# A change to a kernel

A Trainium2 kernel in raw Bass. Each change is traced through the code before it is run; then its result is given, and at the end why.

## The inputs

From the reference program:

~~~python
D_MODEL = 1024
BATCH = 1
SEQ = 512
DEPTH = 1
MIX_WIDTH = D_MODEL
DA_HEADS = 4
DA_QK_DIM = 64
DA_V_DIM = 2 * DA_QK_DIM
DA_WIDTH = DA_HEADS * DA_V_DIM
RET_HEADS = 4
RET_QK_DIM = 64
RET_V_DIM = 2 * RET_QK_DIM
RET_WIDTH = RET_HEADS * RET_V_DIM
Q_BLOCK = 128
RET_CHUNK = 128
EPS = 1e-6
DA_Q_COLS = DA_HEADS * 2 * DA_QK_DIM
DA_K_COLS = DA_HEADS * 2 * DA_QK_DIM
DA_V_COLS = DA_WIDTH
DA_G_COLS = DA_WIDTH
RET_Q_COLS = RET_HEADS * RET_QK_DIM
RET_K_COLS = RET_HEADS * RET_QK_DIM
RET_V_COLS = RET_WIDTH
RET_G_COLS = RET_WIDTH
IN_WIDTH = DA_Q_COLS + DA_K_COLS + DA_V_COLS + DA_G_COLS + RET_Q_COLS + RET_K_COLS + RET_V_COLS + RET_G_COLS
CONV_WIDTH = D_MODEL
CONV_K = 3
N_Q_HEADS = 16
N_KV_HEADS = 4
HEAD_DIM = 64
ATTN_WIDTH = N_Q_HEADS * HEAD_DIM
KV_WIDTH = N_KV_HEADS * HEAD_DIM
WINDOW = 128
BLOCK = 128
N_BRANCHES = 2
NEG_INF = -1e30
IN_COLS = sum(IN_SIZES)
SPLIT_POINTS = tuple(int(c) for c in np.cumsum(IN_SIZES)[:-1])
_drawn_inputs = setup_inputs
def setup_inputs(seed=0):
    out = dict(first_inputs(seed))
    for name, value in second_inputs(seed + 1).items():
        if name != "x":
            out[name + "_2"] = value
    return out
def setup_inputs(seed=0):
    import zlib
    import numpy as np
    out = dict(_drawn_inputs(seed))
    spreads = {}
    factors = {'norm_w': 3.102,
     'q_norm_w': 8.0,
     'k_norm_w': 8.0,
     'lambda_q1': 64.0,
     'lambda_q2': 3.71,
     'lambda_k2': 5.695,
     'subln_w': 8.0,
     'q_norm_g_2': 39.417,
     'k_norm_g_2': 33.595,
     'sinks_2': 64.0,
     'gate_b_2': 64.0,
     'norm_g_2': 3.589}
    for name, (base, spread) in spreads.items():
        noise = np.random.default_rng([zlib.crc32(name.encode()), seed]).standard_normal(out[name].shape)
        drawn = base * np.exp(spread * noise) if base else spread * noise
        out[name] = __import__('jax').numpy.asarray(drawn.astype(out[name].dtype))
    for name, factor in factors.items():
        out[name] = (out[name] * factor).astype(out[name].dtype)
    return out
~~~

## The kernel

This version passes the check below. Parts that the changes do not touch are left out, as marked.

~~~python
from contextlib import ExitStack
import concourse.bass as bass
from concourse import mybir
F32 = mybir.dt.float32
F32R = mybir.dt.float32r
I32 = mybir.dt.int32
ALU = mybir.AluOpType
ACT = mybir.ActivationFunctionType
AXX = mybir.AxisListType.X
P = 128
S = 512
ST = S // P
D = 1024
KC = D // P
EPS = 1e-6
LAMBDA_INIT = 0.8 - 0.6
HD = 64
QK_SCALE = HD ** -0.5
DA_HEADS = 4
RET_HEADS = 4
KV_HEADS = 4
GROUP = 4
TAB = (2 * ST - 1) * P
CENTRE = (ST - 1) * P
BIG = 1e30
R_GATE = 3 * KC
R_KW = R_GATE + 2 * KC
ROWS = R_KW + 5
SLOTS = 4
SPLIT_AHEAD = 3
RSQRT_SEED = 0x5F3759DF
NAT, TRA = "natural", "transposed"
(U_K, U_Q, U_V, U_RQK, U_RV, U_GA, U_GR, U_O0, U_O1, U_KV, U_Q20, U_Q21, U_Z0, U_Z1) = range(14)
U_CONV = 14
U_COUT = U_CONV + KC
UNITS = U_COUT + KC // 4
AOUT = 4 * U_COUT
OUT_PIECES = 7 * 2
COUT = AOUT + OUT_PIECES
GATES = 4 * UNITS + OUT_PIECES
(A11, A12, A22, S1, S2, S3, S4) = range(7)
LEFT = [(0, 0, 0), (0, 4, 0), (0, 4, 256), (1, 4, 256), (1, 0, 0), (1, 0, 256), (1, 4, 0)]
ORIGINAL = {A11: (0, 0), A12: (1, 0), S4: (1, 1)}
SUM = {S1: 0, S2: 1, S3: 2, A22: 3}
GATE_ORDER = [A11, A12, S2, S1, S4, S3, A22]
OUT_ORDER = [A11, A12, A22, S2, S1, S4, S3]
GROUPS = 4
ATTENDED = 3
PAIRS = KC // 2
PRODUCTS = 7 * PAIRS
FINAL = GATES + PRODUCTS
PIECES = FINAL + 2 * len(LEFT)
RING = 2 * SLOTS
EARLY = 2
BANK_OF = [0, 2, 1, 3, 0, 1, 2]
ADDS = [1, 1, 1, 0, 4, 3, 1]
COMBINED = {A11: 0, A12: 1, S2: 2, S1: 3, S4: 4, S3: 6, A22: 7}
LEAD = 5
SX_AT = [(1, 1), (0, 0), (0, 1), (1, 0)]
ROUNDED_BY_ACT = GATES + EARLY + SLOTS
ROUND_AT = {n: max(n - GATES - LEAD, (n - ROUNDED_BY_ACT) // 2 + 1) for n in range(ROUNDED_BY_ACT, PIECES)}
LOW_BY_DMA = []
ROUNDED_AT = {n: [n + SPLIT_AHEAD] for n in range(GATES - SPLIT_AHEAD)}
ROUNDED_AT.update({GATES - 3: [GATES, GATES + 1], GATES - 2: [GATES + 2], GATES - 1: [GATES + 3], GATES: [GATES + 4, GATES + 5]})
COPY_AT = range(4 * U_RQK, 4 * U_O0)
GROUP_ORDER = [ATTENDED, 0, 1, 2]
GATHER_ORDER = [(g, step) for pair in ((ATTENDED, 0), (1, 2))
                for g, step in ((pair[0], 0), (pair[0], 1), (pair[1], 0), (pair[1], 1),
                                (pair[0], 2), (pair[1], 2), (pair[0], 3), (pair[1], 3))]
SUM_AT = range(4 * U_Z0 + 3, 4 * U_Z0 + 3 + 2 * len(GATHER_ORDER), 2)
def unit_piece(n):
    return divmod(n if n < AOUT else n - OUT_PIECES, 4)
def lows_split(n):
    return sum(m not in LOW_BY_DMA for m in range(n + 1))
def slot_of(n):
    if n < GATES:
        return n % SLOTS
    if n < GATES + EARLY:
        return RING + n - GATES
    i = (n - GATES - EARLY) % RING
    return i if i >= SLOTS else (i + GATES) % SLOTS
def landings(n):
    return sum((2 if GATES <= m < FINAL else 1) * (slot_of(m) == slot_of(n)) for m in range(n + 1))
def added(product, s, i=0):
    return 2 * sum(ADDS[:product]) + s * ADDS[product] + i + 1
CV, CB, CC, CZ, Q2, K2, Z2, G2 = 0, 1024, 2048, 3072, 4096, 5120, 5632, 6656
def unit_columns(u):
    if u < U_CONV:
        return [
            (NAT, [("w_in", 512)]), (NAT, [("w_in", 0)]), (NAT, [("w_in", 1024)]),
            (NAT, [("w_in", 2048)]), (NAT, [("w_in", 2560)]),
            (TRA, [("w_in", 1536 + P * j) for j in range(4)]), (TRA, [("w_in", 3072 + P * j) for j in range(4)]),
            (NAT, [("w_out", 0)]), (NAT, [("w_out", 512)]),
            (NAT, [("w_in_2", K2)]), (NAT, [("w_in_2", Q2)]), (NAT, [("w_in_2", Q2 + 512)]),
            (TRA, [("w_in_2", Z2 + P * j) for j in range(4)]),
            (TRA, [("w_in_2", Z2 + 512 + P * j) for j in range(4)])][u]
    if u < U_COUT:
        t = u - U_CONV
        return TRA, [("w_in_2", c + P * t) for c in (CV, CC, CB, CZ)]
    return TRA, [("w_conv_out_2", P * (4 * (u - U_COUT) + j)) for j in range(4)]
UNIT = [unit_columns(u) for u in range(UNITS)]
NATURAL_BEFORE = [sum(UNIT[v][0] == NAT for v in range(u)) for u in range(UNITS)]
DA_STEPS = DA_HEADS * ST
WIN_STEPS = ST * KV_HEADS
DA_FIRST = 4 * U_RQK
RET_FIRST = DA_STEPS + 4
RET_NORMS = (RET_FIRST + 3, RET_FIRST + 5, RET_FIRST + 9, RET_FIRST + 11)
WIN_FIRST = 4 * U_Z0 + 5
X_AGAIN_AT = range(4 * U_O0 + 3, 4 * U_O0 + 7)
SO_SUM_AT = (AOUT - 4, AOUT - 3, AOUT - 3, AOUT - 2)
SO_HI_AT = ((AOUT - 1, 0), (AOUT - 1, 1), (AOUT, 0), (AOUT, 1))
SO_LOW_AT = ((AOUT, 0), (AOUT, 1), (AOUT + 1, 1), (AOUT + 2, 1))
XS_HOOKS = (7, 7, 8, 9)
XD_HOOKS = (10, 11, 12, 13, 14, 15, 16, 18)
TURNS = [("KT", U_Q, 0, 3), ("QT", U_V, 0, 4), ("KT2", U_Q20, 0, 3), ("QT2", U_Q21, 0, 3), ("QT2", U_Z0, 4, 4)]
def steps_after(n, half):
    out = []
    i = 2 * n + half
    if i == 0:
        out.append(("XT", 2))
    if 0 <= i < 5:
        out.append(("XT", 3 + i))
    i = 2 * (n - 4 * U_O1 - 1) + half
    if 0 <= i < 4:
        out.append(("XT", KC + i))
    i = 2 * (n - 4 * U_KV) + half - 1
    if 0 <= i < 4:
        out.append(("XT", KC + 4 + i))
    for b, unit in enumerate((U_K, U_KV)):
        i = 2 * (n - 4 * unit) + half
        if i == (2, 4)[b]:
            out.append(("RS_X", b))
        if i == 6 and b == 0:
            out.append(("RS_ROW", b))
    if (n, half) == (2, 1):
        out.append(("ROWS", 0))
    if (n, half) == (2, 1):
        out.append(("PARAMS", 0))
    i = 2 * (n - 4 * U_GA) + half
    if 2 <= i < 2 + 2 * KC and i % 2 == 0:
        out.append(("GATE", i // 2 - 1))
    for kind, unit, first, later in TURNS:
        j = 2 * (n - 4 * unit) + half - later
        if 0 <= j < 4:
            out.append((kind, first + j))
    i = 2 * (n - 4 * U_KV) + half
    out += [("XS", s) for s in range(ST) if XS_HOOKS[s] == i]
    if i in XD_HOOKS:
        out.append(("XD", XD_HOOKS.index(i)))
    if (n, half) == (4 * U_RQK + 1, 0):
        out.append(("DECAYS", 0))
    if half == 0 and 4 * U_RQK + 2 <= n < 4 * U_RQK + 2 + RET_HEADS:
        out.append(("DMAT", n - 4 * U_RQK - 2))
    g = 2 * (n - DA_FIRST) + half
    if 3 <= g < DA_STEPS + 3:
        out.append(("AV", g - 3))
    if 2 <= g < DA_STEPS + 2:
        out.append(("TW", g - 2))
    if 0 <= g < DA_STEPS:
        out.append(("S", g))
    if 1 <= g < DA_STEPS + 1:
        out.append(("W", g - 1))
    if 3 <= g < DA_STEPS + 3 and g % ST == (ST - 1 + 3) % ST:
        out.append(("AN", (g - 3) // ST))
    out += [("ON", h) for h in range(DA_HEADS) if g == DA_STEPS + 3 + h // 2]
    if g in (10, 11):
        out.append(("RN", g - 10))
    x = 2 * (g - DA_STEPS - 1)
    if 0 <= x < 4:
        out += [("RT", x), ("RT", x + 1)]
    h, odd = divmod(g - RET_FIRST, 2)
    if not odd:
        if 0 <= h < RET_HEADS:
            out += [("KV", h), ("RS", h)]
        if 1 <= h < RET_HEADS + 1:
            out.append(("RA", h - 1))
    finals = {21: 0, 22: 1, 23: 2, 25: 3, 27: 4, 29: 5, 32: 6, 34: 7}
    if g in finals:
        out.append(("F", finals[g]))
    if g - 1 in finals:
        out.append(("FL", finals[g - 1]))
    if g in RET_NORMS:
        out.append(("RB", RET_NORMS.index(g)))
    k, phase = divmod(2 * (n - WIN_FIRST) + half, 3)
    if phase == 0:
        if 0 <= k < WIN_STEPS:
            out.append(("S2", k))
        if 2 <= k < WIN_STEPS + 2:
            out += [("AV2", k - 2), ("AG", k - 2)]
    elif phase == 1:
        if 1 <= k < WIN_STEPS + 1:
            out.append(("TP", k - 1))
        if 0 <= k < WIN_STEPS:
            out.append(("W2", k))
    i = 2 * (n - WIN_FIRST) + half - 3 * (WIN_STEPS + 2)
    if 0 <= i < KC:
        out.append(("OS", i))
    return out
def tiles_wait(n, half):
    k, phase = divmod(2 * (n - WIN_FIRST) + half, 3)
    return half == 1 and 0 <= k < WIN_STEPS + 2 and phase in (0, 1)
def splits_wait(n, half):
    k, phase = divmod(2 * (n - WIN_FIRST) + half, 3)
    return half == 1 and 0 <= k < WIN_STEPS + 2 and phase == 2
STEPS = {(n, half): steps_after(n, half) for n in range(PIECES) for half in range(2)}
BANK_T_USERS = ("KT", "QT", "TW", "F", "KT2", "QT2", "TP")
T_USE = {}
for _n in range(PIECES):
    for _half in range(2):
        for _step in STEPS[(_n, _half)]:
            if _step[0] in BANK_T_USERS:
                T_USE[_step] = len(T_USE)
def tiles_done(n, half):
    u, q = unit_piece(n)
    if n >= GATES or AOUT <= n < COUT:
        return []
    if UNIT[u][0] == TRA:
        return [(u, q)] if half == 1 else []
    return [(u, 2 * half), (u, 2 * half + 1)] if q == 3 else []
def build(nc, a):
    with ExitStack() as ctx:
        def sb(name, shape, dt=F32, stack=ctx):
            return stack.enter_context(nc.sbuf_tensor(name, shape, dt))
        def sem(name):
            return ctx.enter_context(nc.semaphore(name))
# ... lines 226 to 374 left out
        def quarter(t, row, col):
            return t[:, 4 * col:4 * col + 4, row * 256:row * 256 + 256]
        BANK_ORDER = (0, 2, 1, 3)
        def left_of(hi, lo, s_hi, s_lo, product):
            source, chunk, token = LEFT[product]
            return [t[:, chunk:chunk + 4, token:token + 256] for t in ((hi, lo), (s_hi, s_lo))[source]]
        def sum_of_attended(product):
            place = {S2: 0, S1: 1, S4: 2}
            if product == S3:
                return [quarter(t, 1, 0) for t in (o2_hi, o2_lo)]
            return [t[:, 4 * place[product]:4 * place[product] + 4, :] for t in (so_hi, so_lo)]
        def left_of_attended(product):
            source, chunk, token = LEFT[product]
            if source:
                return sum_of_attended(product)
            return [t[:, chunk:chunk + 4, token:token + 256] for t in (o2_hi, o2_lo)]
        def pair_of(t, c, r):
            return t[:].rearrange("p (h k) s -> p k h s", h=2)[:, c, :, r * 256:r * 256 + 256]
        def w_block(group, row, col):
            w, c = (("w_in_2", G2), ("w_in_2", G2 + D), ("w_out_2", 0), ("w_attn_out_2", 0))[group]
            return a[w][0, 512 * row:512 * row + 512, c + 512 * col:c + 512 * col + 512]
        def right_of(group, product):
            if product in ORIGINAL:
                return w_block(group, *ORIGINAL[product])
            return w_sums[4 * group + SUM[product]]
        def ring(n):
            slot = slot_of(n)
            raw, hi, lo = ((w_raw, w_hi, w_lo), (w_raw2, w_hi2, w_lo2), (w_raw3, w_hi3, w_lo3))[slot // SLOTS]
            return [t[:, slot % SLOTS, :] for t in (raw, hi, lo)]
        def ring_parts(n, i):
            t = ring(n)[i]
            if AOUT <= n < COUT:
                return [t.rearrange("p (k c) -> p k c", k=4)]
            if n >= FINAL:
                return [t.rearrange("p (k c) -> p k c", k=2)]
            return [t[:, 512 * g:512 * g + 512].rearrange("p (k c) -> p k c", k=4) for g in range(2)]
        def sources(n):
            if n < COUT:
                pair, i = divmod(n - AOUT, 7)
                return [right_of(ATTENDED, OUT_ORDER[i])[:, 256 * pair:256 * pair + 256].rearrange("(k p) c -> p k c", p=P)]
            if n >= FINAL:
                product, h = divmod(n - FINAL, 2)
                return [right_of(2, product)[256 * h:256 * h + 256, :].rearrange("(k p) c -> p k c", p=P)]
            c, i = divmod(n - GATES, 7)
            return [right_of(g, GATE_ORDER[i])[:, c * P:(c + 1) * P].rearrange("(k p) c -> p k c", p=P) for g in range(2)]
        def wait_room(eng, n):
            if n >= GATES + EARLY + RING:
                eng.wait_ge(piece_done, n - RING + 1)
            elif n >= ROUNDED_BY_ACT:
                eng.wait_ge(piece_done, GATES)
            elif n >= GATES + EARLY:
                eng.wait_ge(piece_done, n - EARLY - SLOTS + 1)
            elif n >= GATES:
                eng.wait_ge(piece_done, COUT)
            elif n >= SLOTS:
                eng.wait_ge(piece_done, n - SLOTS + 1)
        def q2(h):
            if h < 8:
                return q2_stack[:, h, :].rearrange("p (s q) -> p s q", s=ST)
            return (yc_hi if h < 12 else yc_lo)[:, 2:2 + ST, (h % 4) * P:(h % 4 + 1) * P]
        def halves(c):
            return (slice(0, HD), slice(HD, P))[::1 - 2 * c]
        def two_keys(block):
            return score[:].rearrange("p b (h k) -> p h b k", h=2)[:, :, :, block * P:(block + 1) * P]
        def own_scores(rows_):
            return rows_.rearrange("p (h b) k -> p h b k", h=2)
        stage2 = prob2[:].rearrange("p a b s -> p (a b s)").rearrange("p (t s) -> p t s", t=4)
        proj = ctx.enter_context(nc.psum_tensor("proj", [P, SLOTS, S], F32))
        score = ctx.enter_context(nc.psum_tensor("score", [P, 2, S], F32))
        bank_t = ctx.enter_context(nc.psum_tensor("bank_t", [P, S], F32))
        bank_o = ctx.enter_context(nc.psum_tensor("bank_o", [P, S], F32))
        def o2_heads(rows_, odd):
            return bank_o[rows_, :].rearrange("p (c odd q) -> p c odd q", c=2, odd=2)[:, :, odd, :]
# ... lines 448 to 481 left out
        decay_arg = sem("decay_arg"); decay_done = sem("decay_done")
        ret_scaled = sem("ret_scaled"); q_decayed = sem("q_decayed"); halves_set = sem("halves_set")
        rt_done = sem("rt_done"); rt_free = sem("rt_free")
        kr_done = sem("kr_done"); kr_free = sem("kr_free")
        gates_done = sem("gates_done")
# ... lines 487 to 509 left out
        sums_of_w = nc.dram_tensor("w_sums", [512, 4 * GROUPS * 512], F32, kind="Internal").ap()
        w_sums = [sums_of_w[:, 512 * i:512 * i + 512] for i in range(4 * GROUPS)]
        def wait_tile(eng, u, j):
            if UNIT[u][0] == NAT and j < 3:
                eng.wait_ge(natural_done, 3 * NATURAL_BEFORE[u] + j + 1)
            else:
                eng.wait_ge(piece_done, 4 * u + j + 1 + (OUT_PIECES if u >= U_COUT else 0))
        def wait_evacuated(eng, u, j):
            eng.wait_ge(evacuated[j], u + 1)
        def wait_block(eng, product, s):
            if s == 0:
                eng.wait_ge(first_tile, product + 1)
            else:
                eng.wait_ge(piece_done, FINAL + 2 * product + 2)
        def bank(u, j):
            return proj[:, j, :]
# ... lines 526 to 530 left out
        def out_bank(x):
            return gate_banks[(x + SLOTS) % 8]
        def raw_sum(product):
            return quarter(gT2, *{S1: (1, 1), S3: (1, 0), S2: (0, 0), S4: (0, 1)}[product])
        N_PARAMS = 18
        block = ctx.enter_context(nc.Block())
        @block.sync
        def _(sp):
# ... lines 539 to 576 left out
            def copy_block(i):
                group, t = GROUP_ORDER[i // 4], i % 4
                sp.dma_start(w_sums[4 * group + t], w_block(group, *((0, 0), (1, 1), (1, 1), (1, 0))[t])).then_inc(w_copied[group], 16)
            def load_x_again(i):
                if i == 0:
                    sp.wait_ge(av_done, DA_STEPS + RET_HEADS)
                h, pair = divmod(i, 2)
                tiles, columns = slice(2 * pair, 2 * pair + 2), slice(512 * h, 512 * h + 512)
                sp.dma_start(x1[:, tiles, columns],
                             a["x"][0, 256 * pair:256 * pair + 256, columns].rearrange("(t p) d -> p t d", p=P)).then_inc(x_again[h], 16)
# ... lines 587 to 614 left out
            def prepare_mask():
                pool.wait_ge(piece_done, 4 * U_KV)
                pool.memset(mask[:], 0.0).then_inc(pool_chain, 1)
                pool.wait_ge(pool_chain, 2)
                pool.affine_select(out=mask[:], in_=mask[:], compare_op=ALU.is_ge, fill=BIG, base=P,
                                   pattern=[[-1, 2 * P]], channel_multiplier=1).then_inc(pool_chain, 1)
                pool.wait_ge(pool_chain, 3)
                pool.affine_select(out=mask[:], in_=mask[:], compare_op=ALU.is_ge, fill=BIG, base=-1,
                                   pattern=[[1, 2 * P]], channel_multiplier=-1).then_inc(setup_mask, 1)
            def round_piece(n):
                raw, hi, _ = ring(n)
                pool.wait_ge(raw_landed[slot_of(n)], 16 * landings(n))
                wait_room(pool, n)
                pool.tensor_scalar(hi, raw, 1.0, 1.0, ALU.mult, ALU.mult).then_inc(hi_done, 1)
# ... lines 629 to 643 left out
            def gather(i):
                group, step = GATHER_ORDER[i]
                t = (0, 2, 1, 3)[step]
                if step == 0:
                    pool.wait_ge(w_copied[group], 16 * 4)
                if step >= 2:
                    pool.wait_ge(w_gathered[group], 16 * step)
                source = (w_block(group, 0, 1), w_sums[4 * group], w_block(group, 0, 1), w_sums[4 * group + 1])[t]
                pool.dma_start(w_sums[4 * group + t], source, accum_op=ALU.add).then_inc(w_gathered[group], 16)
# ... lines 653 to 666 left out
            def gather_low(n):
                i = LOW_BY_DMA.index(n)
                pool.wait_ge(minus_done, i + 1)
                for part_of_low, source in zip(ring_parts(n, 2), sources(n)):
                    pool.dma_start(part_of_low, source, accum_op=ALU.add).then_inc(low_landed[i], 16)
# ... lines 672 to 698 left out
        def _(act):
# ... lines 700 to 702 left out
            def done(ins):
                chain[0] += 1
                ins.then_inc(act_chain, 1)
                act.wait_ge(act_chain, chain[0])
            def take_xt(m):
                b, c = divmod(m, KC)
                act.wait_ge(xt_done, m + 1)
                if m == KC + 4:
                    act.wait_ge(ssq_done, 3 * ST)
                act.activation(x_raw[b][0][:, c, :], xt_banks[c % 4], ACT.Copy, scale=norm_cols[:, m:m + 1]).then_inc(xt_hi_done, 1)
            def row_squares(s):
                act.wait_ge(x_first, 16)
                for i in range(4):
                    act.wait_ge(x_landed[i], 16)
                act.activation(sq_x[:, s, :], x_in[:, s, :], ACT.Square, accum_out=ssq[:, s:s + 1]).then_inc(ssq_done, 1)
# ... lines 718 to 723 left out
            def square(dst, src, buffers=1):
                if squares[0] >= buffers:
                    act.wait_ge(sq_used, squares[0] - buffers + 1)
                act.activation(dst, src, ACT.Square).then_inc(sq_done, 1)
                squares[0] += 1
            def distance_table(h):
                act.activation(table[:, h % 2, :], diff[:], ACT.Abs, scale=2.0 ** (-8.0 * (h + 1) / DA_HEADS)).then_inc(distance_done, 1)
            def round_out(n):
                raw, hi, _ = ring(n)
                act.wait_ge(raw_landed[slot_of(n)], 16 * landings(n))
                wait_room(act, n)
                act.activation(hi, raw, ACT.Copy).then_inc(out_hi_done, 1)
            def round_block(n):
                raw, hi, _ = ring(n)
                act.wait_ge(raw_landed[slot_of(n)], 16 * landings(n))
                wait_room(act, n)
                act.activation(hi, raw, ACT.Copy).then_inc(block_hi_done, 1)
                if n in LOW_BY_DMA:
                    act.wait_ge(block_hi_done, n - ROUNDED_BY_ACT + 1)
                    act.activation(ring(n)[2], hi.bitcast(F32), ACT.Copy, scale=-1.0).then_inc(minus_done, 1)
            def take_first(c):
                act.wait_ge(out_combined, OUT_PIECES)
                if c:
                    act.wait_ge(combined, 7 * (c - 1) + COMBINED[S2])
                act.wait_ge(piece_done, GATES + 7 * c + 1)
                act.activation(u_sum, gate_banks[7 * c % 8], ACT.Copy).then_inc(u_copied, 1)
            def take_first_out(pair):
                act.wait_ge(yc_done, KC)
                if pair:
                    act.wait_ge(out_combined, COMBINED[S2])
                act.wait_ge(piece_done, AOUT + 7 * pair + 1)
                act.activation(u_sum, out_bank(7 * pair), ACT.Copy).then_inc(out_first, 1)
            def take_tanh(c, r):
                act.wait_ge(combined, 7 * c + COMBINED[(S4, A22)[r]])
                for h in range(2):
                    for g in range(2):
                        t = KC * g + c + 4 * h
                        x = logit[:, r, h, g, :]
                        last = act.activation(x, x, ACT.Tanh, bias=half_b[:, t:t + 1], scale=0.5 - h)
                last.then_inc(logits_done, 1)
            def round_merged(c, r):
                act.wait_ge(gated, 6 * c + 3 * r + 3)
                act.activation(pair_of(m_hi, c, r)[:, r:2, :], pair_of(part, c, r)[:, r:2, :], ACT.Copy).then_inc(m_hi_done, 1)
# ... lines 767 to 790 left out
            def take_low(m):
                act.wait_ge(av2_done, m + 1)
                if m:
                    act.wait_ge(o2_gated, m)
                for odd in range(2):
                    act.activation(o2_sum[odd * HD:(odd + 1) * HD, :, :], o2_heads(slice(HD, P), odd), ACT.Copy).then_inc(o2_low, 1)
            def take_retention(m):
                act.wait_ge(rt_done, m + 1)
                if m == 0:
                    act.wait_ge(halves_set, 4)
                if m == 2:
                    act.wait_ge(av_done, DA_STEPS)
                if m < 2:
                    for c in range(2):
                        last = act.activation(rk_own[:, 2 * m + c, :], score[:, m % 2, :], ACT.Copy, scale=half_of[:, c:c + 1])
                else:
                    last = act.activation(rqT[:, m - 2, :], score[:, m % 2, :], ACT.Copy)
                last.then_inc(rt_free, 1)
            for n in range(PIECES):
                for half in range(2):
                    for kind, m in STEPS[(n, half)]:
                        if kind == "RT":
                            take_retention(m)
                    for u, j in tiles_done(n, half):
# ... lines 815 to 900 left out
                    for kind, m in STEPS[(n, half)]:
# ... lines 902 to 940 left out
                        elif kind == "S":
                            act.wait_ge(neg_max, m + 1)
                            for mp in range(2):
                                act.activation(prob[:, m % 2, mp, :], prob[:, m % 2, mp, :], ACT.Exp,
                                               bias=neg_mx[:, m % 2, mp:mp + 1],
                                               accum_out=den[:, m % 2, mp:mp + 1]).then_inc(exp_done, 1)
                            if m % ST == 0 and ST <= m < DA_STEPS - ST:
                                distance_table(m // ST + 1)
                        elif kind == "RA" or kind == "AV" and m % ST == ST - 1:
                            h = m // ST if kind == "AV" else DA_HEADS + m
                            act.wait_ge(av_done, m + 1 if kind == "AV" else DA_STEPS + m + 1)
                            if h >= 4:
                                act.wait_ge(t_done, T_USE[("F", h - 4)] + 1)
# ... lines 954 to 1016 left out
        def _(dve):
            chain = [0]
            def done(ins):
                chain[0] += 1
                ins.then_inc(dve_chain, 1)
                dve.wait_ge(dve_chain, chain[0])
            def rsqrt(n, width):
                v, y, t = rs_v[:, 0:n], rs_y[:, 0:n], rs_t[:, 0:n]
                done(dve.tensor_scalar(v, v, 1.0 / width, EPS, ALU.mult, ALU.add))
                done(dve.tensor_scalar(t.bitcast(I32), v.bitcast(I32), 1, None, ALU.logical_shift_right))
                done(dve.tensor_scalar(y.bitcast(I32), t.bitcast(I32), -1.0, float(RSQRT_SEED), ALU.mult, ALU.add))
                for _ in range(3):
                    done(dve.scalar_tensor_tensor(out=t, in0=y, scalar=-0.5, in1=y, op0=ALU.mult, op1=ALU.mult))
                    done(dve.tensor_tensor(t, t, v, ALU.mult))
                    done(dve.scalar_tensor_tensor(out=y, in0=t, scalar=1.5, in1=y, op0=ALU.add, op1=ALU.mult))
            def take_xt_low(m):
                b, c = divmod(m, KC)
                dve.wait_ge(xt_hi_done, m + 1)
                dve.scalar_tensor_tensor(out=x_raw[b][1][:, c, :], in0=xt_banks[c % 4], scalar=norm_cols[:, m:m + 1],
                                         in1=x_raw[b][0][:, c, :].bitcast(F32), op0=ALU.mult, op1=ALU.subtract).then_inc(xt_split, 1)
            def split_piece(n):
                if AOUT <= n < COUT:
                    dve.wait_ge(out_hi_done, n - AOUT + 1)
                elif n < ROUNDED_BY_ACT:
                    dve.wait_ge(hi_done, n + 1 - (OUT_PIECES if n >= COUT else 0))
                else:
                    dve.wait_ge(block_hi_done, n - ROUNDED_BY_ACT + 1)
                raw, hi, lo = ring(n)
                dve.tensor_tensor(lo, raw, hi.bitcast(F32), ALU.subtract).then_inc(w_split, 1)
# ... lines 1046 to 1056 left out
            def prepare_columns():
                dve.wait_ge(params, 16 * N_PARAMS)
                dve.wait_ge(rows_turned, 1)
                done(dve.tensor_copy(cols[:], score[:, 0, 0:ROWS]))
                done(dve.tensor_tensor_reduce(lam_j[:], lam_v[:, 0, :], lam_v[:, 2, :], 1.0, 0.0, ALU.mult, ALU.add, lam_s[:, 0:1]))
                dve.tensor_tensor_reduce(lam_j[:], lam_v[:, 1, :], lam_v[:, 3, :], 1.0, 0.0, ALU.mult, ALU.add,
                                         lam_s[:, 1:2]).then_inc(lam_sum, 1)
                dve.tensor_scalar(qws[:], qw, QK_SCALE, None, ALU.mult).then_inc(weights_ready, 1)
# ... lines 1065 to 1086 left out
            def prepare_distances():
                dve.wait_ge(setup, 2)
                dve.tensor_copy(diff[:], table[:, 0, :].bitcast(I32)).then_inc(diff_done, 1)
# ... lines 1090 to 1106 left out
            def prepare_matrix(h):
                near = diff[:, CENTRE:CENTRE + P]
                for c in range(2):
                    dve.tensor_scalar(decays[:, c, h, :], decays[:, c, RET_HEADS - 1, :], log_g[:, 4 * c + h:4 * c + h + 1], None, ALU.mult)
                done(dve.tensor_scalar(dmat[:, h, :], near, neg_log_b[:, h:h + 1], None, ALU.mult))
                dve.scalar_tensor_tensor(out=dmat[:, h, :], in0=near, scalar=log_g[:, h:h + 1], in1=dmat[:, h, :],
                                         op0=ALU.mult, op1=ALU.min).then_inc(decay_arg, 1)
            sums = [0]
            def head_sums(dst, buf, heads):
                sums[0] += 1
                dve.wait_ge(sq_done, sums[0])
                dve.tensor_reduce(dst, buf.rearrange("p (h d) -> p h d", h=heads), AXX, ALU.add).then_inc(sq_used, 1)
            tanhs = [KC]
            def split_convolved(t):
                done(dve.tensor_copy(yc_hi[:, t, :], acc[:]))
                dve.tensor_tensor(yc_lo[:, t, :], acc[:], yc_hi[:, t, :].bitcast(F32), ALU.subtract).then_inc(yc_done, 1)
# ... lines 1123 to 1196 left out
            def attended_low(i):
                product = (S2, S1, S4, S3)[i]
                dve.wait_ge(so_summed, (3, 1, 4, 2)[i])
                dve.wait_ge(so_hi_done, i + 1)
                hi, lo = sum_of_attended(product)
                dve.tensor_tensor(lo, raw_sum(product), hi.bitcast(F32), ALU.subtract).then_inc(so_split, 1)
# ... lines 1203 to 1208 left out
                def out(r, h):
                    return y_b[:, 4 * h + 2 * pair:4 * h + 2 * pair + 2, 256 * r:256 * r + 256]
# ... lines 1211 to 1232 left out
                def add(out, one, other, op):
                    dve.tensor_tensor(out, one, other, op).then_inc(sx_summed, 1)
                    sx_count[0] += 1
                    dve.wait_ge(sx_summed, sx_count[0])
                def minus(out, one, other):
                    dve.scalar_tensor_tensor(out=out, in0=one, scalar=-1.0, in1=other, op0=ALU.mult, op1=ALU.subtract).then_inc(sx_summed, 1)
                    sx_count[0] += 1
                    dve.wait_ge(sx_summed, sx_count[0])
# ... lines 1241 to 1257 left out
            def input_low(q):
                dve.wait_ge(sx_hi_done, q + 1)
                dve.tensor_tensor(quarter(sx_lo, *SX_AT[q]), quarter(sx, *SX_AT[q]), quarter(sx_hi, *SX_AT[q]).bitcast(F32),
                                  ALU.subtract).then_inc(sx_split, 1)
# ... lines 1262 to 1288 left out
            def gate(c, r):
                ta, tb = (logit[:, r, :, g, :] for g in range(2))
                merged_here = pair_of(part, c, r)
                dve.wait_ge(logits_done, 2 * c + r + 1)
                dve.scalar_tensor_tensor(out=merged_here, in0=ta, scalar=1.0, in1=merged_here, op0=ALU.add, op1=ALU.mult).then_inc(gated, 1)
                dve.scalar_tensor_tensor(out=tb, in0=tb, scalar=1.0, in1=pair_of(y_b, c, r), op0=ALU.add, op1=ALU.mult).then_inc(gated, 1)
                dve.wait_ge(gated, 6 * c + 3 * r + 2)
                dve.tensor_tensor(merged_here, tb, merged_here, ALU.add).then_inc(gated, 1)
            def merged_low(c, r):
                dve.wait_ge(m_hi_done, 2 * c + r + 1)
                hi, lo, raw = (pair_of(t, c, r)[:, r:2, :] for t in (m_hi, m_lo, part))
                dve.tensor_tensor(lo, raw, hi.bitcast(F32), ALU.subtract).then_inc(merged, 1)
# ... lines 1301 to 1320 left out
            def left_sums(c):
                m11, m21, m12, m22 = (part[:, t, r * 256:r * 256 + 256] for t in (c, c + 4) for r in range(2))
                dve.wait_ge(merged, 2 * c + 2)
                done(dve.tensor_tensor(m22, m22, m21, ALU.subtract))
                done(dve.tensor_tensor(m21, m11, m21, ALU.subtract))
                done(dve.scalar_tensor_tensor(out=m11, in0=m22, scalar=-1.0, in1=m11, op0=ALU.mult, op1=ALU.subtract))
                dve.scalar_tensor_tensor(out=m12, in0=m12, scalar=-1.0, in1=m11, op0=ALU.mult, op1=ALU.subtract).then_inc(s_summed, 1)
            def left_lows(c):
                for i, t in enumerate((c, c + 4)):
                    dve.wait_ge(s_hi_done, 2 * c + i + 1)
                    last = dve.tensor_tensor(s_lo[:, t, :], part[:, t, :], s_hi[:, t, :].bitcast(F32), ALU.subtract)
                last.then_inc(s_split, 1)
# ... lines 1333 to 1339 left out
                def add(i, out, one, other, op=ALU.add):
                    if added(product, s, i) > 1:
                        dve.wait_ge(x_added, added(product, s, i) - 1)
                    dve.tensor_tensor(out, one, other, op).then_inc(x_added, 1)
# ... lines 1344 to 1363 left out
            def take_steps(n, half):
                for kind, m in STEPS[(n, half)]:
# ... lines 1366 to 1402 left out
                    elif kind == "KT2":
                        dve.wait_ge(qk2_hi_done, m + 1)
                        dve.scalar_tensor_tensor(out=k2_lo[:, m, :], in0=bank_t[:], scalar=k2w, in1=k2_hi[:, m, :].bitcast(F32),
                                                 op0=ALU.mult, op1=ALU.subtract).then_inc(t_free, 1)
                    elif kind == "QT2":
                        for c in range(2):
                            here, there = halves(c)
                            dve.wait_ge(qk2_hi_done, KV_HEADS + 2 * m + c + 1)
                            low = dve.scalar_tensor_tensor(out=q2(2 * m + c)[there, :, :], in0=bank_t[here, :].rearrange("p (s q) -> p s q", s=ST),
                                                           scalar=q2ws[here, :], in1=q2(2 * m + c)[here, :, :].bitcast(F32),
                                                           op0=ALU.mult, op1=ALU.subtract)
                        low.then_inc(t_free, 1)
                    elif kind == "XD":
                        dve.wait_ge(xd_hi_done, m + 1)
                        dve.scalar_tensor_tensor(out=xt_lo[:, m, :], in0=xd_banks[m % 3], scalar=norm_cols[:, KC + m:KC + m + 1],
                                                 in1=xt_hi[:, m, :].bitcast(F32), op0=ALU.mult, op1=ALU.subtract).then_inc(xt_scaled, 1)
                    elif kind == "GATE":
                        dve.wait_ge(th_done, m + 1)
                        dve.scalar_tensor_tensor(out=gT[:, m, :], in0=th[:], scalar=1.0, in1=gT[:, m, :],
                                                 op0=ALU.add, op1=ALU.mult).then_inc(gates_done, 1)
                    elif kind == "S":
                        h, i = divmod(m, ST)
                        sl = m % 2
                        if i == 0:
                            dve.wait_ge(distance_done, h + 1)
                        dve.wait_ge(scores_done, m + 1)
                        if m >= 2:
                            dve.wait_ge(t_done, T_USE[("TW", m - 2)] + 1)
                        for mp in range(2):
                            dve.tensor_tensor_reduce(prob[:, sl, mp, :], score[:, mp, :], table[:, h % 2, CENTRE - i * P:CENTRE - i * P + S],
                                                     1.0, -3e38, ALU.subtract, ALU.max, mx[:, sl, mp:mp + 1]).then_inc(score_read, 1)
                        dve.wait_ge(score_read, 2 * m + 2)
                        dve.tensor_scalar(neg_mx[:, sl, :], mx[:, sl, :], -1.0, None, ALU.mult).then_inc(neg_max, 1)
                    elif kind == "W":
                        sl = m % 2
                        if m >= 8 and m % ST == 0:
                            dve.wait_ge(o_free, m // ST - 1)
                        dve.wait_ge(exp_done, 2 * m + 2)
                        done(dve.reciprocal(rec[:, m % 8, :], den[:, sl, :]))
                        done(dve.scalar_tensor_tensor(out=lam_rec[:, sl, :], in0=rec[:, m % 8, 1:2], scalar=den[:, sl, 0:1], in1=neg_lam[:],
                                                      op0=ALU.mult, op1=ALU.mult))
                        dve.scalar_tensor_tensor(out=prob[:, sl, 0, :], in0=prob[:, sl, 1, :], scalar=lam_rec[:, sl, 0:1],
                                                 in1=prob[:, sl, 0, :], op0=ALU.mult, op1=ALU.add).then_inc(weight_done, 1)
                    elif kind == "RN":
                        dve.wait_ge(decay_done, 1)
                        if m == 0:
                            for j in range(ST):
                                wait_evacuated(dve, U_RQK, j)
                        dve.tensor_tensor(k_decay[:, :, :, m, :], rqk[:, :, 256:512].rearrange("p s (h d) -> p s h d", h=RET_HEADS),
                                          ret_c[:, m, :].unsqueeze(1).unsqueeze(3).broadcast_to([P, ST, RET_HEADS, HD]),
                                          ALU.mult).then_inc(ret_scaled, 1)
                    elif kind == "RT" and m >= 2:
                        if m == 2:
                            dve.wait_ge(decay_done, 3)
                        dve.wait_ge(rt_done, m + 1)
                        for c in range(2):
                            here, h = slice(c * HD, (c + 1) * HD), 2 * (m - 2) + c
                            for d in range(2):
                                last = dve.tensor_tensor(q_decT[d * HD:(d + 1) * HD, h, :].rearrange("p (s q) -> p s q", s=ST),
                                                         score[here, m % 2, :].rearrange("p (s q) -> p s q", s=ST),
                                                         decays[here, d, h, :].unsqueeze(1).broadcast_to([HD, ST, P]), ALU.mult)
                        last.then_inc(q_decayed, 1)
                    elif kind == "KV":
                        kv, state = ([t[:, c * P:(c + 1) * P] for c in range(ST)] for t in (score[:, 0, :], prob[:, m % 2, 1, :]))
                        f, b = slice(0, HD), slice(HD, P)
                        dve.wait_ge(kr_done, 2 * m + 1)
                        if m < 2:
                            dve.wait_ge(weight_done, DA_STEPS)
                        else:
                            dve.wait_ge(av_done, DA_STEPS + m - 1)
                        dve.memset(state[0][f, :], 0.0)
                        dve.memset(state[3][b, :], 0.0)
                        dve.tensor_copy(state[1][f, :], kv[0][f, :])
                        done(dve.tensor_copy(state[2][b, :], kv[3][b, :]))
                        for k in (1, 2):
                            dve.scalar_tensor_tensor(out=state[k + 1][f, :], in0=state[k][f, :], scalar=ret_c[f, 2, m:m + 1],
                                                     in1=kv[k][f, :], op0=ALU.mult, op1=ALU.add)
                            back = dve.scalar_tensor_tensor(out=state[2 - k][b, :], in0=state[3 - k][b, :], scalar=ret_c[b, 3, m:m + 1],
                                                            in1=kv[3 - k][b, :], op0=ALU.mult, op1=ALU.add)
                            if k == 1:
                                done(back)
                        back.then_inc(kr_free, 1)
                    elif kind == "RS":
                        dve.wait_ge(kr_done, 2 * m + 2)
                        if m == 0:
                            dve.wait_ge(decay_done, 2)
                        if m < 2:
                            dve.wait_ge(t_done, T_USE[("TW", DA_STEPS - 1)] + 1)
                        dve.tensor_tensor(prob[:, m % 2, 0, :].rearrange("p (c q) -> p c q", c=ST), score[:, 1, :].rearrange("p (c q) -> p c q", c=ST),
                                          dmat[:, m, :].unsqueeze(1).broadcast_to([P, ST, P]), ALU.mult).then_inc(kr_free, 1)
                    elif kind == "AN":
                        h = m
                        head_sums(rs_v[:, ST * h:ST * h + ST], sq[:], ST)
                        if h == DA_HEADS - 1:
                            dve.wait_ge(sq_used, sums[0])
                            rsqrt(DA_STEPS, P)
                    elif kind == "ON":
                        o = o_raw[:, m, :, :]
                        dve.tensor_tensor(o, o, rs_y[:, ST * m:ST * m + ST].unsqueeze(2).broadcast_to([P, ST, P]), ALU.mult).then_inc(o_normed, 1)
                    elif kind == "RB":
                        h = m
                        head_sums(rs_v[:, 0:ST], sq[:], ST)
                        dve.wait_ge(sq_used, sums[0])
                        dve.wait_ge(o_normed, DA_HEADS + h)
                        rsqrt(ST, P)
                        o = o_raw[:, h, :, :]
                        dve.tensor_tensor(o, o, rs_y[:, 0:ST].unsqueeze(2).broadcast_to([P, ST, P]), ALU.mult).then_inc(o_normed, 1)
                    elif kind == "F":
                        dve.wait_ge(t_done, T_USE[(kind, m)] + 1)
# ... lines 1512 to 1615 left out
        def _(pe):
            def wait_low(n):
                if n in LOW_BY_DMA:
                    pe.wait_ge(low_landed[LOW_BY_DMA.index(n)], 16 * len(sources(n)))
                else:
                    pe.wait_ge(w_split, lows_split(n))
            def products(out, left, right, first, last):
                pe.matmul(out, left[0], right[0], start=first, stop=False)
                pe.matmul(out, left[0], right[1], start=False, stop=False)
                return pe.matmul(out, left[1], right[0], start=False, stop=last)
            def transposes(step, sources, outs):
                if step[0] == "TP" and step[1]:
                    pe.wait_ge(pT_done, step[1])
                elif step[0] == "KT":
                    if step[1] >= 2:
                        pe.wait_ge(t_free, T_USE[step] - 1)
                elif T_USE[step]:
                    pe.wait_ge(t_free, T_USE[step])
                for src, dst in zip(sources, outs):
                    last = pe.transpose(dst, src, ident[:])
                last.then_inc(t_done, 1)
            def quarters(t):
                return [t[:, c * P:(c + 1) * P] for c in range(4)]
            def step(kind, m):
# ... lines 1640 to 1667 left out
                        last = pe.transpose(xd_banks[m % 3][:, s * P:(s + 1) * P], xs[:, m, s * P:(s + 1) * P], ident[:])
                    last.then_inc(xd_done, 1)
                elif kind == "ROWS":
                    pe.wait_ge(params, 16 * N_PARAMS)
                    pe.wait_ge(xt_split, 5)
                    pe.transpose(score[:, 0, 0:ROWS], rows[:], ident[0:ROWS, 0:ROWS]).then_inc(rows_turned, 1)
                elif kind in ("KT", "QT"):
                    pe.wait_ge(heads_done, ST if kind == "KT" else 2 * ST)
                    src = k_heads if kind == "KT" else stage
                    transposes((kind, m), [src[:, s, m * P:(m + 1) * P] for s in range(ST)], quarters(turn_banks[m % 2 if kind == "KT" else 0]))
                elif kind == "S":
                    h, i = divmod(m, ST)
                    if m == 0:
                        pe.wait_ge(t_free, T_USE[("QT", 3)] + 1)
                    else:
                        pe.wait_ge(score_read, 2 * m)
                    for mp in range(2):
                        q = q_stack[:, 2 * h + mp, i * P:(i + 1) * P]
                        pe.matmul(score[:, mp, :], q, k_hi2[:, 2 * h + mp, :], start=True, stop=False)
                        last = pe.matmul(score[:, mp, :], q, k_lo2[:, 2 * h + mp, :], start=False, stop=True)
                    last.then_inc(scores_done, 1)
                elif kind == "TW":
                    pe.wait_ge(weight_done, m + 1)
                    transposes((kind, m), quarters(prob[:, m % 2, 0, :]), quarters(bank_t))
                elif kind == "AV":
                    h, i = divmod(m, ST)
                    pe.wait_ge(t_free, T_USE[("TW", m)] + 1)
                    if m == 0:
                        for j in range(ST):
                            wait_evacuated(pe, U_V, j)
                    if i == 0 and h:
                        pe.wait_ge(o_free, h)
                    for c in range(4):
                        last = pe.matmul(bank_o[:, i * P:(i + 1) * P], wT[:, m % 2, c * P:(c + 1) * P],
                                         va[:, c, h * P:(h + 1) * P], start=(c == 0), stop=(c == 3))
                    last.then_inc(av_done, 1)
                elif kind == "RT":
                    if m < 2:
                        pe.wait_ge(score_read, 2 * DA_STEPS)
                    else:
                        pe.wait_ge(rt_free, m - 1)
                    if m == 0:
                        for j in range(ST):
                            wait_evacuated(pe, U_RQK, j)
                    for s in range(ST):
                        if m < 2:
                            src = rqk[:, s, 256 + m * P:256 + (m + 1) * P]
                        else:
                            src = rqk[:, s, (m - 2) * P:(m - 1) * P]
                        last = pe.transpose(score[:, m % 2, s * P:(s + 1) * P], src, ident[:])
                    last.then_inc(rt_done, 1)
                elif kind == "KV":
                    if m == 0:
                        pe.wait_ge(rt_free, 4)
                        pe.wait_ge(q_decayed, 2)
                        pe.wait_ge(ret_scaled, 2)
                        for j in range(ST):
                            wait_evacuated(pe, U_RV, j)
                    else:
                        pe.wait_ge(kr_free, 2 * m - 1)
                    for c in range(ST):
                        last = pe.matmul(score[:, 0, c * P:(c + 1) * P], k_decay[:, c, m, :, :].rearrange("p c d -> p (c d)"),
                                         vr[:, c, m * P:(m + 1) * P], start=True, stop=True)
                    last.then_inc(kr_done, 1)
                elif kind == "RS":
                    if m:
                        pe.wait_ge(kr_free, 2 * m)
                    for c in range(ST):
                        last = pe.matmul(score[:, 1, c * P:(c + 1) * P], rk_own[:, m, c * P:(c + 1) * P],
                                         rqT[:, m // 2, c * P:(c + 1) * P], start=True, stop=True)
                    last.then_inc(kr_done, 1)
                elif kind == "RA":
                    pe.wait_ge(kr_free, 2 * m + 2)
                    pe.wait_ge(o_free, DA_HEADS + m)
                    for c in range(ST):
                        tile = slice(c * P, (c + 1) * P)
                        pe.matmul(bank_o[:, tile], prob[:, m % 2, 0, tile], vr[:, c, m * P:(m + 1) * P], start=True, stop=False)
                        last = pe.matmul(bank_o[:, tile], q_decT[:, m, tile], prob[:, m % 2, 1, tile], start=False, stop=True)
                    last.then_inc(av_done, 1)
                elif kind == "F":
                    pe.wait_ge(o_normed, m + 1)
                    transposes((kind, m), [o_raw[:, m % 4, i, :] for i in range(ST)], quarters(bank_t))
                elif kind == "KT2":
                    pe.wait_ge(heads_done, 3 * ST)
                    transposes((kind, m), [k_dup[:, s, m * P:(m + 1) * P] for s in range(ST)], quarters(bank_t))
                elif kind == "QT2":
                    pe.wait_ge(heads_done, (4 + m // 4) * ST)
                    held = stage2 if m < 4 else stage3
                    transposes((kind, m), [held[:, s, (m % 4) * P:(m % 4 + 1) * P] for s in range(ST)], quarters(bank_t))
                elif kind == "S2":
                    i, j = divmod(m, KV_HEADS)
                    keys = slice(max(i - 1, 0) * P, (i + 1) * P)
                    width = P if i == 0 else 2 * P
                    if m == 0:
                        pe.wait_ge(t_free, T_USE[("QT2", 7)] + 1)
                    else:
                        pe.wait_ge(score2_read, m)
                    for r in range(GROUP):
                        dst = score[:, r % 2, (r // 2) * 256:(r // 2) * 256 + width]
                        pe.matmul(dst, q2(GROUP * j + r)[:, i, :], k2_hi[:, j, keys], start=True, stop=False)
                        last = pe.matmul(dst, q2(GROUP * j + r)[:, i, :], k2_lo[:, j, keys], start=False, stop=True)
                    last.then_inc(scores2, 1)
                elif kind == "TP":
                    pe.wait_ge(weight2_done, m + 1)
                    transposes((kind, m), [prob2[:, m % 2, r, 0:P] for r in range(GROUP)], quarters(bank_t))
                elif kind == "AV2":
                    i, j = divmod(m, KV_HEADS)
                    pe.wait_ge(pT_split, m + 1)
                    if m == 0:
                        for s in range(ST):
                            wait_evacuated(pe, U_KV, s)
                        pe.wait_ge(o_free, DA_HEADS + RET_HEADS)
                    else:
                        pe.wait_ge(o2_summed, 2 * m)
                    tiles = 1 if i == 0 else 2
                    for c in range(tiles):
                        v_parts = v2[:, i - c, j, :, :].rearrange("p c d -> p (c d)")
                        pe.matmul(bank_o[:], v_parts, pT_hi[:, c, :, :].rearrange("p r q -> p (r q)"), start=c == 0, stop=False)
                        last = pe.matmul(bank_o[:], v_parts, pT_lo[:, c, :, :].rearrange("p r q -> p (r q)"), start=False, stop=c == tiles - 1)
                    last.then_inc(av2_done, 1)
            def keep_busy(count):
                for _ in range(count):
                    pe.matmul(bank(U_K, 3)[:, 0:256], sq[:, 0:P], sq[:, 0:256], start=True, stop=True)
# ... lines 1791 to 1797 left out
            def wait_combined_out(x):
                pair, i = divmod(x, 7)
                if i == 0:
                    pe.wait_ge(out_first, pair + 1)
                else:
                    pe.wait_ge(out_combined, 7 * pair + COMBINED[OUT_ORDER[i]])
# ... lines 1804 to 1900 left out
            def wait_combined(x):
                c, i = divmod(x, 7)
                if i == 0:
                    pe.wait_ge(u_copied, c + 1)
                else:
                    pe.wait_ge(combined, 7 * c + COMBINED[GATE_ORDER[i]])
# ... lines 1907 to 1948 left out
_INS = ["x", "norm_w", "w_in", "q_norm_w", "k_norm_w", "lambda_q1", "lambda_k1", "lambda_q2", "lambda_k2", "subln_w",
        "ret_decay_fwd", "ret_decay_bwd", "w_out", "norm_g_2", "w_in_2", "conv_w_2", "q_norm_g_2", "k_norm_g_2",
        "sinks_2", "w_conv_out_2", "w_attn_out_2", "gate_b_2", "w_out_2"]
def kernel(**inputs):
# ... lines 1953 to 1958 left out
    for name in _INS:
        v = _np.ascontiguousarray(inputs[name])
        arrays[f"in_{name}_dram"] = v
        args[name] = nc.dram_tensor(f"in_{name}_dram", v.shape, _mybir.dt.from_np(v.dtype), kind="ExternalInput").ap()
    args["out"] = nc.dram_tensor("out_0_dram", (1, S, D), _mybir.dt.float32, kind="ExternalOutput").ap()
# ... lines 1964 to 1967 left out
~~~

## The check

Each version is built for the chip and then run in the instruction-level simulator with its race detector on. The run must end, and the outputs must be finite and agree with the reference within bounds. A version can fail by a data race, a semaphore race, a deadlock, NaN or inf, wrong values, a read of memory that it has not written, or a refusal by the build. The simulator fills memory that was never written with NaN and refuses most reads of bytes that still belong to an earlier tile. The race detector takes semaphore waits and drains, with what follows from them, as order. Queue order serves between TensorE's matmuls and transposes, except in the row-tile case below; on another engine it does not order a compute instruction's write after an earlier compute instruction's read, whatever the distance. It also counts as data races, when nothing orders them, two engines on one PSUM bank and 32-partition quadrant, reads included; two matmuls from different row tiles of one tiling mode into one bank and quadrant; and two Pool instructions in which different Q7 cores both read or both write the same 16 partitions, the cores being counted from each operand's start partition. A wait on an engine's compute instruction covers its earlier compute instructions. Most reads of SBUF or PSUM bytes last written under another tensor's name are refused, padding included.

## Change 1, to the kernel above

~~~diff
--- before.py
+++ after.py
@@ -103,8 +103,8 @@
 DA_STEPS = DA_HEADS * ST
 WIN_STEPS = ST * KV_HEADS
 DA_FIRST = 4 * U_RQK
-RET_FIRST = DA_STEPS + 4
-RET_NORMS = (RET_FIRST + 3, RET_FIRST + 5, RET_FIRST + 9, RET_FIRST + 11)
+RET_FIRST = DA_STEPS + 5
+RET_NORMS = (RET_FIRST + 3, RET_FIRST + 5, RET_FIRST + 7, RET_FIRST + 9)
 WIN_FIRST = 4 * U_Z0 + 5
 X_AGAIN_AT = range(4 * U_O0 + 3, 4 * U_O0 + 7)
 SO_SUM_AT = (AOUT - 4, AOUT - 3, AOUT - 3, AOUT - 2)
@@ -152,6 +152,9 @@
     if half == 0 and 4 * U_RQK + 2 <= n < 4 * U_RQK + 2 + RET_HEADS:
         out.append(("DMAT", n - 4 * U_RQK - 2))
     g = 2 * (n - DA_FIRST) + half
+    x = 2 * (g - DA_STEPS - 1)
+    if 0 <= x < 4:
+        out += [("RT", x), ("RT", x + 1)]
     if 3 <= g < DA_STEPS + 3:
         out.append(("AV", g - 3))
     if 2 <= g < DA_STEPS + 2:
@@ -165,9 +168,6 @@
     out += [("ON", h) for h in range(DA_HEADS) if g == DA_STEPS + 3 + h // 2]
     if g in (10, 11):
         out.append(("RN", g - 10))
-    x = 2 * (g - DA_STEPS - 1)
-    if 0 <= x < 4:
-        out += [("RT", x), ("RT", x + 1)]
     h, odd = divmod(g - RET_FIRST, 2)
     if not odd:
         if 0 <= h < RET_HEADS:
@@ -1454,7 +1454,7 @@
                     elif kind == "RT" and m >= 2:
                         if m == 2:
                             dve.wait_ge(decay_done, 3)
-                        dve.wait_ge(rt_done, m + 1)
+                        dve.wait_ge(rt_free, m + 1)
                         for c in range(2):
                             here, h = slice(c * HD, (c + 1) * HD), 2 * (m - 2) + c
                             for d in range(2):
@@ -1719,7 +1719,7 @@
                 elif kind == "KV":
                     if m == 0:
                         pe.wait_ge(rt_free, 4)
-                        pe.wait_ge(q_decayed, 2)
+                        pe.wait_ge(q_decayed, 1)
                         pe.wait_ge(ret_scaled, 2)
                         for j in range(ST):
                             wait_evacuated(pe, U_RV, j)
@@ -1732,6 +1732,8 @@
                 elif kind == "RS":
                     if m:
                         pe.wait_ge(kr_free, 2 * m)
+                    else:
+                        pe.wait_ge(q_decayed, 2)
                     for c in range(ST):
                         last = pe.matmul(score[:, 1, c * P:(c + 1) * P], rk_own[:, m, c * P:(c + 1) * P],
                                          rqT[:, m // 2, c * P:(c + 1) * P], start=True, stop=True)
~~~

### Trace

1. Hunks in diff order.
 - `RET_FIRST` goes from 20 to 21, and `RET_NORMS` from (23, 25, 29, 31) to (24, 26, 28, 30). This moves KV, RS, RA and RB, with `score`, `prob`, `bank_o`, `sq`, `rs_v`, `rs_y` and `o_raw`.
 - The RT entries move ahead of AV/TW/S/W in each list.
 - DVE's RT waits `rt_free` instead of `rt_done`.
 - PE's KV 0 waits `q_decayed` 1 instead of 2.
 - PE's RS 0 gains `q_decayed` 2.

2. The new positions, by g.
 - RT 0,1 are at g=17 and RT 2,3 at g=18.
 - KV and RS are at 21, 23, 25, 27, and RA at 23, 25, 27, 29.
 - RB is at 24, 26, 28, 30.
 - F stays at 21, 22, 23, 25, 27, 29, 32, 34. RT is no bank_t user, so `T_USE` keeps its numbers.

3. RT on PE. At g=17 RT 0 and 1 precede AV 14 and TW 15. Their `score_read` 32 comes from S 15 at g=15. At g=18 RT 2 waits `rt_free` 1 and RT 3 waits 2; ACT meets both with `take_retention(0)` and `(1)`. Both `score` banks are therefore drained before they are rewritten.

4. Does moving RT before AV 15 deadlock?
 - ACT's `take_retention(2)` waits `av_done` 16. PE reaches AV 15 after RT 3, which needs only `rt_free` 2.
 - AV 15 waits for the t_free of TW 15, whose step is at g=17. The TW consumer lines are left out, but the step precedes g=18 on every engine.
 - DVE then waits `rt_free` 3 and 4, which ACT gives after `av_done` 16 and `rt_done` 4.
 - None of PE's visible waits at g=18 needs DVE's RT result, so no cycle appears.

5. Do ACT and DVE read one PSUM bank at once? The Trainium skill's PSUM page counts read against read on one bank and quadrant as a collision. Formerly AN 3 stood before DVE's RT, and its `dve.wait_ge(sq_done, sums[0])` followed ACT's retention reads. Now RT precedes AN 3, so that cover is gone. The replacement `dve.wait_ge(rt_free, m + 1)` asks for 3 when m=2 and 4 when m=3. Each value follows ACT's own copy of bank m%2, so DVE reads strictly after it. ACT's copy of m=3 uses bank 1 while DVE reads bank 0.

6. KV 0 writes `score[:, 0]`. Its readers were ACT at m=2, closed by `rt_free` 4, and DVE at m=2. `q_decayed` rises once per m, from `last`, so 1 means m=2 is finished. DVE may still read bank 1 for m=3, which is another bank. RS 0 writes bank 1 after `q_decayed` 2. RA 0 reads all of `q_decT` behind RS 0 on PE, so that 2 covers it as well.

7. Does `q_decT` or `rqT` overwrite something still read? The allocations are left out. DVE's first write now follows `rt_free` 3, hence `av_done` 16, which covers every attention matmul and transpose. ACT's `rqT` writes also follow `av_done` 16. `rk_own` is different: `rt_done` 1 no longer covers AV 14 and TW 15. Those read `wT`, `va` and `prob`; whether `rk_own` shares their bytes is not printed, so nothing shown makes this a fault.

8. KV/RS/RA handshakes.
 - m=0: DVE gives `kr_free` 1 and 2. PE's KV 1 waits 1, RS 1 waits 2 and RA 0 waits 2 with `o_free` 4.
 - m=2: DVE's KV waits `av_done` 17 (RA 0, g=23) before reusing `prob[:, 0]`; RS 2 follows it on DVE.
 - m=3: `av_done` 18 is RA 1 at g=25, before KV 3 at 27.
 - m=0 also waits for TW 15's `t_done` before `prob[:, 0, 0]`.

9. ACT's RA and `o_raw`. RA 0..3 at 23, 25, 27, 29 wait for F 0..3 at 21, 22, 23, 25, all earlier. RA 0 and F 2 share g=23, but RA 0 needs only F 0.

10. RB and `sq`. Squares at 23, 25, 27, 29 are reduced at 24, 26, 28, 30, so production and reduction alternate. RB 0 waits `o_normed` 4, complete at g=20 through the ON steps; later RBs wait on the previous RB's increment. F 4..7 need `o_normed` 5..8, given at 24, 26, 28, 30 against 27, 29, 32, 34. No F runs ahead of its norm.

11. Later readers: `load_x_again` waits `av_done` 20. RA 3 at g=29 is n=26, ahead of n=31. U_KV's squares begin after n=36, so the order of square and `head_sums` is kept.

12. Weighing: the deadlock, bank and count suspicions close. What remains is unseen aliasing around `rk_own`, together with ACT work that might rely on RA's old position. The riskiest new access is DVE's earlier read of `score` beside ACT, closed by `dve.wait_ge(rt_free, m + 1)`. The forecast is a pass.

Verdict before the run: it passes the check (chance of passing: 81 in 100).

### Result

The version passed the check. It also gave the right result on a Trainium2 chip.

## Why change 1 passed

A near version deadlocked:

~~~text
DeadlockException: Deadlock detected!
simulate(): machine quiescent with 15 timeline(s) still parked — deadlock:
  Core 0: DVE waits for ACT, ACT waits for DVE.
  Core 0: DVE is stuck at I-2924 (TensorTensor, kernel.py:1517): mix_hi_done (Sem183) is 5 and must be >= 6. ACT I-1291 (Activation, kernel.py:966) would add 1, but comes 1 instruction after I-1289, where ACT is stuck; 2 more instructions would add to it.
  Core 0: ACT is stuck at I-1289 (Activation, kernel.py:727): sq_used (Sem156) is 14 and must be >= 15. DVE I-2926 (TensorReduce, kernel.py:1118) would add 1, but comes 1 instruction after I-2924, where DVE is stuck; 13 more instructions would add to it.
[cut]
~~~

From that version to this one:

~~~diff
--- before.py
+++ after.py
@@ -105,5 +105,5 @@
 DA_FIRST = 4 * U_RQK
 RET_FIRST = DA_STEPS + 5
-RET_NORMS = (RET_FIRST + 3, RET_FIRST + 5, RET_FIRST + 9, RET_FIRST + 11)
+RET_NORMS = (RET_FIRST + 3, RET_FIRST + 5, RET_FIRST + 7, RET_FIRST + 9)
 WIN_FIRST = 4 * U_Z0 + 5
 X_AGAIN_AT = range(4 * U_O0 + 3, 4 * U_O0 + 7)
~~~

The easiest place to break is the single `sq` buffer between ACT's squares and DVE's `head_sums`. `square` waits on `sq_used` (`squares[0] - buffers + 1`), and `head_sums` raises it.

With `RET_FIRST` = 21, RA 0 to 3 are at g = 23, 25, 27, 29. `RET_NORMS` with offsets 3, 5, 7, 9 puts RB 0 to 3 at 24, 26, 28, 30, so each reduction precedes the next square.

The near version kept 9 and 11, so RB 2 stood at 30, after RA 3 at 29. ACT stopped there: `sq_used` 14, needed 15. The `TensorReduce` that would raise it sat behind a DVE `TensorTensor` waiting for `mix_hi_done` 6. That is likely FL 5: `finals` has `29: 5`, FL follows one g later, and `steps_after` appends FL before RB. Its increment comes from ACT's activation just after the stuck square, likely F 5 at g=29. The lines that use `mix_hi_done` are left out.

The old kernel had RA 3 at 28, RB 2 at 29 and FL 5 at 30, so RB 2 came before FL 5. The deciding rule is from the code and the message: each engine runs its waits in list order.

The trace in hindsight. The forecast was right. Step 10 decided it: "production and reduction alternate" holds, 23/24, 25/26, 27/28, 29/30. It did not follow the FL link that turns a late reduction into a cycle, and step 12 ranked the `score` read as riskiest instead; step 5's closing of that read by `rt_free` 3 and 4 is sound.
Step 6 is false in "RA 0 reads all of `q_decT`": the matmul reads `q_decT[:, m, tile]`, head 0 only, which DVE writes at RT 2; its ordering conclusion still holds. The other numbers recount correctly.
Steps 4 and 7 rested partly on left-out lines, the TW consumer and the allocations. The pass reports no deadlock through TW 15 and no race on `rk_own`, and the chip run gave the right result.

To carry over. When a producer step is moved later while its single-buffer consumer has a separate schedule table, check that each consumer still precedes the next producer, or at least every step on its own engine that waits for work queued behind that producer.
